# A change to a kernel

A Trainium2 kernel in raw Bass. Each change is traced through the code before it is run; then its result is given, and at the end why.

## The inputs

From the reference program:

~~~python
D_MODEL = 2048
BATCH = 1
SEQ = 512
DEPTH = 1
DEC_BATCH = 8
DEC_SEQ = 8
PAST_LEN = 2048
PAGE_SIZE = 128
MIX_WIDTH = D_MODEL
ATTN_WIDTH = MIX_WIDTH // 2
CONV_DIM = MIX_WIDTH - ATTN_WIDTH
HEAD_DIM = 64
N_HEADS = ATTN_WIDTH // HEAD_DIM
KV_HEADS = 4
Q_PER_KV = N_HEADS // KV_HEADS
KV_WIDTH = KV_HEADS * HEAD_DIM
N_BRANCH = 3
BLOCK = 64
N_SEL = 16
WINDOW = 512
CONV_W = 3
D_FF = 4 * D_MODEL
ALPHA = (2.0 * DEPTH) ** 0.25
BETA = (8.0 * DEPTH) ** -0.25
LN_EPS = 1e-5
Q_BLOCK = 32
NEG = -1e30
FORCED_SCORE = 1e9
PROJ_SPLITS = (ATTN_WIDTH, 2 * KV_WIDTH, 2 * KV_WIDTH, 2 * KV_WIDTH, N_HEADS * N_BRANCH, CONV_DIM, CONV_DIM, CONV_DIM)
PROJ_WIDTH = sum(PROJ_SPLITS)
kernel_name = 'nsa_shortconv_hymba_deepnorm_step'
_drawn_inputs = setup_inputs
def setup_inputs(seed: int = 0) -> dict:
    key = jax.random.key(seed)
    ks = jax.random.split(key, 20)
    nrm = jax.random.normal
    f32 = jnp.float32
    n_pages = PAST_LEN // PAGE_SIZE
    n_pool = (DEC_BATCH * n_pages * 5) // 4
    win_buf = min(WINDOW, PAST_LEN)
    page_table = jax.random.permutation(ks[6], n_pool)[:DEC_BATCH * n_pages].reshape(DEC_BATCH, n_pages).astype(jnp.int32)
    return {
        'x_prompt': nrm(ks[0], (BATCH, SEQ, D_MODEL), f32),
        'x_sample': nrm(ks[1], (DEC_BATCH, DEC_SEQ, D_MODEL), f32),
        'cache_cmp': nrm(ks[2], (DEPTH, n_pool, PAGE_SIZE, 2, KV_HEADS, HEAD_DIM), f32),
        'cache_slc': nrm(ks[3], (DEPTH, n_pool, PAGE_SIZE, 2, KV_HEADS, HEAD_DIM), f32),
        'cache_win': nrm(ks[4], (DEPTH, DEC_BATCH, win_buf, 2, KV_HEADS, HEAD_DIM), f32),
        'state_conv': nrm(ks[5], (DEPTH, DEC_BATCH, CONV_W - 1, CONV_DIM), f32),
        'page_table': page_table,
        'w_in': nrm(ks[7], (DEPTH, D_MODEL, PROJ_WIDTH), f32) * D_MODEL ** -0.5,
        'w_cmp_k': (1.0 + 0.1 * nrm(ks[8], (DEPTH, BLOCK, HEAD_DIM), f32)) / BLOCK,
        'w_cmp_v': (1.0 + 0.1 * nrm(ks[9], (DEPTH, BLOCK, HEAD_DIM), f32)) / BLOCK,
        'conv_w': nrm(ks[10], (DEPTH, CONV_W, CONV_DIM), f32) * CONV_W ** -0.5,
        'w_out': nrm(ks[11], (DEPTH, MIX_WIDTH, D_MODEL), f32) * (MIX_WIDTH ** -0.5 * BETA),
        'ln1_g': 1.0 + 0.02 * nrm(ks[12], (DEPTH, D_MODEL), f32),
        'ln1_b': 0.02 * nrm(ks[13], (DEPTH, D_MODEL), f32),
        'w_mlp1': nrm(ks[14], (DEPTH, D_MODEL, D_FF), f32) * D_MODEL ** -0.5,
        'w_mlp2': nrm(ks[15], (DEPTH, D_FF, D_MODEL), f32) * (D_FF ** -0.5 * BETA),
        'ln2_g': 1.0 + 0.02 * nrm(ks[16], (DEPTH, D_MODEL), f32),
        'ln2_b': 0.02 * nrm(ks[17], (DEPTH, D_MODEL), f32),
    }
def setup_inputs(seed=0):
    import zlib
    import numpy as np
    out = dict(_drawn_inputs(seed))
    spreads = {}
    factors = {'cache_cmp': 6.808,
     'cache_slc': 5.639,
     'w_cmp_k': 8.0,
     'w_cmp_v': 8.0,
     'ln1_g': 2.784,
     'ln1_b': 2.677,
     'ln2_g': 2.906,
     'ln2_b': 2.826}
    for name, (base, spread) in spreads.items():
        noise = np.random.default_rng([zlib.crc32(name.encode()), seed]).standard_normal(out[name].shape)
        drawn = base * np.exp(spread * noise) if base else spread * noise
        out[name] = jnp.asarray(drawn.astype(out[name].dtype))
    for name, factor in factors.items():
        out[name] = (out[name] * factor).astype(out[name].dtype)
    return out
~~~

## The kernel

This version passes the check below. Parts that the changes do not touch are left out, as marked.

~~~python
from contextlib import ExitStack
import numpy as np
import concourse.bass as bass
from concourse import mybir
ALU = mybir.AluOpType
ACT = mybir.ActivationFunctionType
AX = mybir.AxisListType
F32 = mybir.dt.float32
F32R = mybir.dt.float32r
I32 = mybir.dt.int32
U32 = mybir.dt.uint32
P = 128
D = 2048
TP = 512
NB, TS = 8, 8
TN = NB * TS
T = TP + TN
TH = T // 2
PAGE, NPAGE = 128, 16
PAST = PAGE * NPAGE
WIN = 512
HD = 64
G, R = 4, 4
BLK = 64
NBLK = PAST // BLK
PBLK = TP // BLK
NSEL = 16
FORCED = 3
CONV = 1024
FF = 8192
EPS = 1e-5
NEG = -1e30
SCALE = HD ** -0.5
ALPHA = 2.0 ** 0.25
KT = D // P
PT_TOK = TP // P
C_Q, C_KV, C_G, C_XIN = 0, 1024, 2560, 2608
C_BG, C_CG = C_XIN + CONV, C_XIN + 2 * CONV
NG = 3 * G * R
NKV = 12
KV_CMP, KV_SLC, KV_WIN = 0, 4, 8
NCONV = CONV // P
S_GATE = 0
S_CONV = 1
S_Q = S_CONV + 3 * NCONV
S_KV = S_Q + 8
S_OUT = S_KV + NKV
S_MLP = S_OUT + KT
CHUNK = 1024
NCHUNK = FF // CHUNK
CT = CHUNK // P
END = S_MLP + NCHUNK * 2 * CT
P_GROUPS = ((), (), (0,), (1, 2), (3, 4), (5,))
P_GROUPS_LAST = ((), (), (0,), (1,), (), (2, 3, 4, 5))
RAW_OUT_DMAS = 5
UNIT_TILE = (0, 0, 3, 3, 1, 1, 2, 2)
UNIT_HEAD = (0, 1, 0, 1, 0, 1, 0, 1)
GROW = 8
GSEQ = P * GROW
NGATH = NB * PAST // GSEQ
XU = 4 * (PT_TOK + 1)
UNITS = PT_TOK * G * R
ROWW = 2 * G * HD
class Chain:
    def __init__(self, eng, sem):
        self.eng, self.sem, self.n, self.loop = eng, sem, 0, 0
    def __call__(self, ins):
        ins.then_inc(self.sem, 1)
        self.n += 1
        return self
    def wait(self):
        self.eng.wait_ge(self.sem, self.loop + self.n)
    def turns(self, count, per_turn):
        start, outer = self.n, self.loop
        with self.eng.Fori(0, count) as i:
            self.loop = outer + i * per_turn
            yield i
            assert self.n == start + per_turn, (self.n - start, per_turn)
        self.n, self.loop = start + per_turn * count, outer
DMAS = [2] * S_OUT + [RAW_OUT_DMAS] * KT + [2] * (END - S_MLP)
def raw_in(s, pairs=0):
    fixed = 16 * sum(DMAS[x] for x in range(s + 1) if x % 2 == s % 2)
    return fixed + pairs * (16 * DMAS[s])
def build(nc, x_prompt, x_sample, cache_cmp, cache_slc, cache_win, state_conv, page_table, w_in, w_cmp_k,
# ... lines 85 to 88 left out
    with ctx:
        def sem(name):
            return ctx.enter_context(nc.semaphore(name))
        base = -(-nc.sbuf_base // 64) * 64
        W0 = base
        A0 = W0 + 6 * 8192
# ... lines 95 to 98 left out
        def at(name, offset, shape, dt=F32):
            return nc.alloc_sbuf_tensor_at(name, shape, dt, offset=offset)
        def const(name, shape, dt=F32):
            t = at(name, fixed[0], shape, dt)
            fixed[0] += -(-int(np.prod(shape[1:])) * 4 // 32) * 32
            assert fixed[0] <= nc.sbuf_usable_end, (name, fixed[0], nc.sbuf_usable_end)
            return t
        w_raw = [at(f"w_raw{i}", W0 + 8192 * i, [P, 2048]) for i in range(2)]
        w_hi = [at(f"w_hi{i}", W0 + 8192 * (2 + i), [P, 2048], F32R) for i in range(2)]
        w_lo = [at(f"w_lo{i}", W0 + 8192 * (4 + i), [P, 2048], F32R) for i in range(2)]
# ... lines 109 to 119 left out
        ZW = 2 + TP + NB * (2 + TS)
# ... lines 121 to 134 left out
        before = at("before", W0 + 47232, [P, TS])
# ... lines 136 to 150 left out
        vbd = at("vbd", X0 + 14080, [P, 2 * R, P])
        sc = at("sc", X0 + 18176, [P, PT_TOK, P])
        cbias = at("cbias", C0 + 6912, [P, PT_TOK, PBLK])
        st1 = at("st1", X0 + 20352, [P, PT_TOK * 16])
        st2 = at("st2", X0 + 20608, [P, PT_TOK * 16])
        pct = at("pct", X0 + 20864, [P, TP])
        ss = at("ss", X0 + 22912, [P, NB, NBLK])
        pg = at("pg", X0 + 23936, [P, NB, NBLK])
        vals = at("vals", X0 + 24960, [P, NB, 40])
        st3 = at("st3", X0 + 26304, [P, NB])
        st4 = at("st4", X0 + 26336, [P, NB])
        m8 = at("m8", X0 + 38656, [P, NB, 8])
        m5 = at("m5", X0 + 38912, [P, NB, 8])
        pcts = at("pcts", X0 + 26368, [NBLK, NB, P])
        vcs = at("vcs", X0 + 30464, [NBLK, NB, 2, P])
        pS = [at(f"pS{i}", X0 + 4096 * i, [P, 2, TP]) for i in range(4)]
        pT = [at(f"pT{i}", X0 + (16384, 20480, 65536)[i], [P, 8, P]) for i in range(3)]
        assert X0 + 65536 + 4096 <= B0
        pq = [at(f"pq{i}", X0 + 24576 + 2048 * i, [P, TP]) for i in range(2)]
        pst = [at(f"pst{i}", X0 + 28672 + 64 * i, [P, 3, 2]) for i in range(4)]
        NS_COLS = PAST + TS + WIN + TS
        sg = [at(f"sg{i}", X0 + 16384 * ((i + 2) % 4), [P, GROW, ROWW]) for i in range(4)]
        assert X0 + 65536 <= B0
        wb = [at(f"wb{i}", W0 + 8192 * (1 - i), [P, WIN // P, ROWW]) for i in range(2)]
        sS = [at("sS0", W0 + 16384, [P, NS_COLS]), at("sS1", B0, [P, NS_COLS])]
        vn = [at(f"vn{i}", B0 + 10304 + 2048 * i, [TS, 2, G * HD]) for i in range(2)]
        kT = [at(f"kT{i}", B0 + 14400 + 4096 * i, [P, 2, 512]) for i in range(2)]
        NPB = 22
        sT = at("sT", B0 + 22592, [P, NPB, P])
        sq_ = [at(f"qb{i}", B0 + 33856 + 1024 * i, [P, 2, P]) for i in range(2)]
        sst = [at(f"sst{i}", B0 + 35904 + 64 * i, [P, 3, 2]) for i in range(2)]
        o_sb = [at(f"o_sb{i}", B0 + 36224 + 512 * i, [P, P]) for i in range(2)]
        smx = [at(f"smx{i}", B0 + 36032 + 64 * i, [P, 8]) for i in range(2)]
        mix_hi = at("mix_hi", A0, [P, KT, T], F32R)
        mix_lo = at("mix_lo", A0 + KT * T * 4, [P, KT, T], F32R)
        h_hi = at("h_hi", A0, [P, KT, T], F32R)
        h_lo = at("h_lo", A0 + KT * T * 4, [P, KT, T], F32R)
        x_r = at("x_r", B0, [P, KT, T])
        h_t = at("h_t", C0, [P, KT, T])
        f_hi = at("f_hi", B0, [P, CT, T], F32R)
        f_lo = at("f_lo", B0 + CT * T * 4, [P, CT, T], F32R)
        Y0 = B0 + KT * T * 4
        sqr = [at(f"sqr{i}", Y0 + 2304 * i, [P, T]) for i in range(2)]
        rstd = at("rstd", Y0 + 4608, [P, T])
        rl = [at(f"rl{i}", Y0 + 2304 * i, [P, T]) for i in range(2)]
        fs = [at(f"fs{i}", Y0 + 4608 + 2304 * i, [P, T]) for i in range(2)]
        o_rows = [at(f"o_rows{i}", A0 + 8192 * i, [P, D]) for i in range(PT_TOK + 1)]
        ident = const("ident", [P, P])
        means = const("means", [P, P])
        sel8 = const("sel8", [P, P // GROW])
        pars = const("pars", [88, P])
        pars_t = const("pars_t", [P, 88])
        st_t = const("st_t", [P, NCONV, NB, 2])
        zlast = const("zlast", [P, NCONV, 2 + 2 * NB])
        pt_i = const("pt_i", [NPAGE // 2, 2 * NB], I32)
        pt_f = const("pt_f", [NPAGE // 2, 2 * NB])
        w_of = const("w_of", [NPAGE // 2, 1])
        spread = const("spread", [NPAGE // 2, P])
        p_of = const("p_of", [P, 1])
        idx = const("idx", [P, NGATH], U32)
        idx1 = [const(f"idx1{i}", [P, 1], U32) for i in range(4)]
        h_sum = const("h_sum", [P, T])
        w_rows = at("w_rows", A0 + 4096, [BLK, 4 * HD])
        wt = const("wt", [P, 2, BLK])
        LN1G, LN1B, LN2G, LN2B, CW = 0, KT, 2 * KT, 3 * KT, 4 * KT
        ps = ctx.enter_context(nc.psum_tensor("ps", [P, 8, 512], F32))
        def banks(a, n, cols):
            return ps[:, a:a + n, 0:cols]
        def flat(a, cols, rows=P):
            return ps[0:rows, a:a + 2, :].rearrange("p b c -> p (b c)")[:, 0:cols]
        x_dram = nc.dram_tensor("x_scratch", [P, KT * T], F32).ap()
# ... lines 222 to 230 left out
        s_hi, s_lo, s_gemm, s_acc = sem("s_hi"), sem("s_lo"), sem("s_gemm"), sem("s_acc")
# ... lines 232 to 248 left out
        s_mhi, s_mlo, s_xr = sem("s_mhi"), sem("s_mlo"), sem("s_xr")
# ... lines 250 to 257 left out
        def times_cmp(v, m):
            rows = gath[v][:, :, m * G * HD:(m + 1) * G * HD].rearrange("p j (g d) -> p j g d", g=G)
            return nc.vector.tensor_tensor(rows, rows, wcmp[:, m, :, :].unsqueeze(2).broadcast_to([P, GROW, G, HD]), ALU.mult)
        def fold_rows(v, half, out):
            g = gath[v]
            return nc.vector.tensor_tensor(out, g[:, 0:half, :], g[:, half:2 * half, :], ALU.add)
        @block.sync
        def _(sp):
            for row, ap in ((LN1G, ln1_g), (LN1B, ln1_b), (LN2G, ln2_g), (LN2B, ln2_b)):
                sp.dma_start(pars[row:row + KT, :], ap.rearrange("o (k p) -> (o k) p", p=P)).then_inc(s_par, 16)
            sp.dma_start(pars[CW:CW + 3 * NCONV, :], conv_w.rearrange("o j (c p) -> (o j c) p", p=P)).then_inc(s_par, 16)
            sp.dma_start(st_in[:, :], state_conv.rearrange("o b j n -> (o b j) n")).then_inc(s_par, 16)
            sp.dma_start(pt_i[:, :], page_table.rearrange("b (h w) -> w (b h)", w=NPAGE // 2),
                         allow_slow_non_contiguous=True).then_inc(s_par, 16)
            for m in range(4):
                sp.dma_start(w_rows[:, m * HD:(m + 1) * HD], (w_cmp_k, w_cmp_v)[m // 2][0]).then_inc(s_wr, 16)
            def load(s, halves, it=0):
                if s >= 2 or not isinstance(it, int):
                    sp.wait_ge(s_lo, s - 1 + it)
                for dst, src in halves:
                    sp.dma_start(dst, src).then_inc(s_w[s % 2], 16)
            def by_k(s, src):
                _, kt, n = src.shape
                dst = w_raw[s % 2][:, :].rearrange("p (k n) -> p k n", n=n)
                return [(dst[:, h:h + kt // 2, :], src[:, h:h + kt // 2, :]) for h in (0, kt // 2)]
            def q_halves(s, a, r):
                dst = w_raw[s % 2][:, :].rearrange("p (k gl n) -> p k gl n", gl=2, n=HD)
                return [(dst[:, :, gl, :], w_q_v[:, :, a, gl, r, :]) for gl in range(2)]
            def conv_cols(u, c):
                return w_in_v[:, :, bass.ds((C_XIN, C_CG, C_BG)[u] + c * P, P)]
            load(S_GATE, by_k(0, w_in_v[:, :, C_G:C_G + P]))
            for t in range(PT_TOK):
                sp.dma_start(x_rows[:, t, :], x_prompt[0, t * P:(t + 1) * P, :]).then_inc(s_x[t], 16)
            sp.dma_start(x_rows[0:TN, PT_TOK, :], x_sample.rearrange("b t d -> (b t) d")).then_inc(s_x[PT_TOK], 16)
            load(S_CONV, by_k(1, conv_cols(0, 0)))
            sp.wait_ge(s_tr, XU)
# ... lines 294 to 321 left out
            for m, out in ((KV_CMP, new_cmp_sample), (KV_SLC, new_slc_sample)):
                sp.dma_start(out[0].rearrange("b t c g d -> (b t) (c g d)"), kvn[0:TN, PT_TOK, m * P:m * P + ROWW]).then_inc(s_kvout, 16)
            sp.dma_start(new_win_sample[0].rearrange("b t c g d -> b t (c g d)")[:, WIN - TS:WIN, :],
                         kvn[0:TN, PT_TOK, KV_WIN * P:KV_WIN * P + ROWW]).then_inc(s_kvout, 16)
            keep_rows = WIN - TS
            sp.dma_start(new_win_sample[0].rearrange("b (x y) c g d -> x b (y c g d)", y=4)[0:keep_rows // 4],
# ... lines 328 to 334 left out
            def load_window(h, i):
                sp.wait_ge(t_pv, 6 * h + 6 + 12 * i)
                sp.dma_start(wb[h][:, :, :].rearrange("p j c -> p (j c)"),
                             win_rows[:, bass.ds(2 * i + h, 1), :].rearrange("p b x -> p (b x)")).then_inc(s_wb[h], 16)
                for m, rows in ((0, new_slc[:, :, 1, :]), (1, new_win[WIN - TS:WIN, :, 1, :])):
                    sp.dma_start(vn[h][:, m, :], rows[:, bass.ds(2 * i + h, 1), :].rearrange("t b x -> t (b x)")).then_inc(s_vn[h], 16)
# ... lines 341 to 345 left out
            def out_loads(s, i, u):
                n = bass.ds(i * (2 * P) + u * P, P)
                dst = w_raw[s % 2]
                loads = [(dst[gl * HD:(gl + 1) * HD, 0:CONV].rearrange("p (r a n) -> p r a n", r=R, a=2)[:, :, a, :],
                          w_att_v[a, gl][:, :, n]) for a in range(2) for gl in range(2)]
                return loads + [(dst[:, CONV:2 * CONV].rearrange("p (k n) -> p k n", n=P), w_cnv_v[:, :, n])]
# ... lines 352 to 354 left out
            load(S_OUT + 1, out_loads(S_OUT + 1, 0, 1))
            sp.dma_start(x_r[:, :, :].rearrange("p k t -> p (k t)"), x_dram).then_inc(s_xr, 16)
            with sp.Fori(1, KT // 2) as i:
                for u in range(2):
# ... lines 359 to 370 left out
            for n in range(XU):
# ... lines 372 to 374 left out
                if t < PT_TOK:
                    sp.dma_start(y_prompt[0, t * P:(t + 1) * P, cols], o_rows[t][:, cols]).then_inc(s_out, 16)
                else:
                    sp.dma_start(y_sample.rearrange("b t d -> (b t) d")[:, cols], o_rows[t][0:TN, cols]).then_inc(s_out, 16)
            sp.wait_ge(s_out, 16 * (1 + XU))
            sp.wait_ge(s_zout, 32)
        @block.gpsimd
        def _(pool):
# ... lines 383 to 408 left out
            def cmp_gather(i, v):
                slot = v % 2
                pool.wait_ge(s_gfree, 1 + v + 2 * i)
                nc.gpsimd.tensor_copy(idx1[slot][:, :], idx[:, bass.ds(2 * i + v, 1)]).then_inc(s_idx1, 1)
                pool.wait_ge(s_idx1, 1 + v + 2 * i)
                pool.sem_inc(s_asked, 1)
                nc.gpsimd.indirect_dma_start(
                    gath[slot][:, :, :].rearrange("p j c -> p (j c)"), None, cmp_rows,
                    bass.IndirectOffsetOnAxis(ap=idx1[slot][:, 0:1], axis=0)).then_inc(s_gath[slot], 16)
            with pool.Fori(0, NGATH // 2) as i:
                for v in range(2):
                    cmp_gather(i, v)
            pool.wait_ge(s_acc, 2 + S_Q)
            pc(nc.gpsimd.memset(tri[:, :, :], 1.0))
            pc(nc.gpsimd.memset(gexp[:, :, :], 0.0))
# ... lines 424 to 439 left out
            pool.sem_inc(s_mask, 1)
            pool.wait_ge(s_gemm, 2 + S_OUT)
            pool.wait_ge(s_cmpv, 2 + NB)
            pc(nc.gpsimd.tensor_copy(cmp_t[:, :, :, :].rearrange("p b m n -> p (b m n)"),
# ... lines 444 to 451 left out
            def seq_q(h, i):
                pool.wait_ge(t_qk, 6 * h + 6 + 12 * i)
                nc.gpsimd.tensor_copy(sq_[h][:, :, :], qbd[:, bass.ds(2 * i + h, 1), :, :].rearrange("p b a n -> p (b a) n")).then_inc(t_qb, 1)
            def seq_gather(h, i):
                for hh in range(2):
                    pool.wait_ge(t_pv, 6 * h + 2 * hh + 2 + 12 * i)
                    nc.gpsimd.tensor_copy(idx1[2 * h + hh][:, :], idx[:, bass.ds(4 * i + 2 * h + hh, 1)]).then_inc(t_i, 1)
                    pool.wait_ge(t_i, 2 * h + hh + 1 + 4 * i)
                    pool.sem_inc(s_asked, 1)
                    nc.gpsimd.indirect_dma_start(
                        sg[2 * h + hh][:, :, :].rearrange("p j c -> p (j c)"), None, slc_rows,
                        bass.IndirectOffsetOnAxis(ap=idx1[2 * h + hh][:, 0:1], axis=0)).then_inc(s_sg[2 * h + hh], 16)
# ... lines 464 to 474 left out
        def split_hi(act, s, pairs=0):
            act.wait_ge(s_w[s % 2], raw_in(s, pairs))
            act.wait_ge(s_gemm, s + 1 + 2 * pairs)
            nc.scalar.activation(w_hi[s % 2][:, :], w_raw[s % 2][:, :], ACT.Copy).then_inc(s_hi, 1)
        def split_lo(dve, s, pairs=0):
            dve.wait_ge(s_hi, s + 1 + 2 * pairs)
            nc.vector.tensor_tensor(w_lo[s % 2][:, :], w_raw[s % 2][:, :], w_hi[s % 2][:, :].bitcast(F32),
                                    ALU.subtract).then_inc(s_lo, 1)
        def acc(s):
            return banks(2 * (s % 2), 2, TH)
        def y_copy(eng, n):
            q, t = n // (PT_TOK + 1), n % (PT_TOK + 1)
            rows = P if t < PT_TOK else TN
            eng.wait_ge(o_tr, n + 1)
            dst, src = o_rows[t][0:rows, q * 512:(q + 1) * 512], ps[0:rows, n % 8, :]
            if n % 2:
                nc.scalar.activation(dst, src, ACT.Copy).then_inc(o_cp[1], 1)
            else:
                nc.vector.tensor_copy(dst, src).then_inc(o_cp[0], 1)
        @block.scalar
        def _(act):
            split_hi(act, S_GATE)
            def x_parts_act(t, n, q):
                act.wait_ge(s_tr, 4 * t + q + 1)
                src = ps[:, q, :].rearrange("p (k c) -> p k c", c=P)[:, :, 0:n]
                cols = bass.ds(t * P, n)
                if q < 3:
                    nc.scalar.activation(x_t[:, 4 * q:4 * q + 4, cols], src, ACT.Copy).then_inc(s_xt, 1)
                nc.scalar.activation(x_hi[:, 4 * q:4 * q + 4, cols], src, ACT.Copy).then_inc(s_xhi, 1)
            with act.Fori(0, PT_TOK) as t:
                for q in range(4):
# ... lines 506 to 530 left out
            for j in range(2 * R):
                act.wait_ge(s_one, 11 + j)
                nc.scalar.activation(mix[:, j, 0:TP], ps[:, j % 4, :], ACT.Copy).then_inc(s_a, 1)
            def p_exp(u, r):
                act.wait_ge(s_mx, u + 3 + 16 * r)
                st, n = pst[u % 4], (UNIT_TILE[u % 8] + 1) * P
                for br in range(2):
                    last = nc.scalar.activation(pS[u % 4][:, br, 0:n], pS[u % 4][:, br, 0:n], ACT.Exp,
                                                bias=st[:, 0, br:br + 1], scale=-1.0, accum_out=st[:, 1, br:br + 1])
                last.then_inc(s_ex, 1)
            def p_q(a, r):
                nc.scalar.activation(pq[a][:, :], q_t[:, bass.ds(r, 1), a, 0:TP].rearrange("p r t -> p (r t)"), ACT.Copy, scale=SCALE).then_inc(s_q, 1)
            def p_act(r, last):
                for u in range(16):
                    nk = UNIT_TILE[u % 8] + 1
                    act.wait_ge(s_pt_, u + 5 + 16 * r)
                    act.wait_ge(s_pv, max(u, 2) + 16 * r)
                    nc.scalar.activation(pT[u % 3][:, 0:2 * nk, :].rearrange("p x q -> p (x q)"), flat(4, 2 * nk * P), ACT.Copy).then_inc(s_pe, 1)
                    if u + 2 < 16 or not last:
                        p_exp(u + 2, r)
                    if u in (7, 13) and not last:
                        act.wait_ge(s_qk, 1 + (8 if u == 7 else 16) + 16 * r)
                        p_q(u // 13, r + 1)
# ... lines 554 to 562 left out
            def k_copy(h, i, c):
                act.wait_ge(t_kt, 5 * h + c + 1 + 10 * i)
                act.wait_ge(t_qk, 6 * h + (10, 11, 13, 14, 15)[c] + 12 * i)
                kp = (h + c) % 2
                nc.scalar.activation(kT[kp][:, :, :], banks(2 * kp, 2, 512), ACT.Copy).then_inc(t_ke, 1)
            def s_exp(h, i):
                act.wait_ge(t_mx, h + 1 + 2 * i)
                for br, (c0, c1) in enumerate(((0, PAST + TS), (PAST + TS, NS_COLS))):
                    last = nc.scalar.activation(sS[h][:, c0:c1], sS[h][:, c0:c1], ACT.Exp,
                                                bias=sst[h][:, 0, br:br + 1], accum_out=sst[h][:, 1, br:br + 1])
                    last.then_inc(t_ex, 1)
            def p_copy(h, i, g):
                act.wait_ge(t_pt, 12 + 6 * h + g + 1 + 12 * i)
                act.wait_ge(t_pv, 6 * h + g + 7 + 12 * i)
                bank = 5 + 2 * (g % 2)
                if g < 5:
                    nc.scalar.activation(sT[:, 4 * g:4 * g + 4, :].rearrange("p x q -> p (x q)"), ps[:, bank, :], ACT.Copy).then_inc(t_pe, 1)
                else:
                    nc.scalar.activation(sT[0:TS, 20:22, :].rearrange("p x q -> p (x q)"), ps[0:TS, bank, 0:2 * P], ACT.Copy).then_inc(t_pe, 1)
            def o_copy(h, i):
                act.wait_ge(t_pv, 12 + 6 * h + 6 + 12 * i)
                nc.scalar.activation(o_sb[h][:, :], ps[:, 6, 0:P], ACT.Copy).then_inc(t_oc, 1)
# ... lines 585 to 635 left out
            def hidden_act(s, v, c, i):
                act.wait_ge(s_gemm, s + 3 + 16 * c + 2 * i)
                act.wait_ge(f_f, v + 1 + 8 * c + 2 * i)
                nc.scalar.activation(rl[v][:, :].rearrange("p (h t) -> p h t", h=2), acc(s), ACT.Relu).then_inc(f_rl, 1)
                act.wait_ge(f_f, 2 + v + 1 + 8 * c + 2 * i)
                nc.scalar.activation(f_hi[:, bass.ds(2 * i + v, 1), :], fs[v][:, :], ACT.Copy).then_inc(f_h, 1)
            def chunk_act(c, last):
                with act.Fori(0, CT // 2) as i:
                    for u in range(2):
                        hidden_act(S_MLP + u, u, c, i)
                        split_hi(act, S_MLP + u + 2, 8 * c + i)
                with act.Fori(0, CT // 2 - last) as i:
                    for u in range(2):
                        split_hi(act, S_MLP + CT + u + 2, 8 * c + i)
# ... lines 650 to 656 left out
        def _(dve):
# ... lines 658 to 673 left out
            def x_lo_part(t, n, q):
                src = ps[:, q, :].rearrange("p (k c) -> p k c", c=P)[:, :, 0:n]
                cols = bass.ds(t * P, n)
                dve.wait_ge(s_xhi, 4 * t + q + 1)
                if q == 3:
                    nc.vector.tensor_copy(x_t[:, 4 * q:4 * q + 4, cols], src).then_inc(s_xtd, 1)
                nc.vector.tensor_tensor(x_lo[:, 4 * q:4 * q + 4, cols], src,
                                        x_hi[:, 4 * q:4 * q + 4, cols].bitcast(F32), ALU.subtract).then_inc(s_xlo, 1)
            with dve.Fori(0, PT_TOK) as t:
                for q in range(4):
# ... lines 684 to 687 left out
            def pieces(s):
                a = acc(s)
                return [(a[:, 0, :], 0), (a[:, 1, 0:TP - TH], TH), (a[:, 1, TP - TH:TH], TP)]
            def done(s, it=0):
                dve.wait_ge(s_gemm, s + 3 + it)
            dve.wait_ge(s_xsave, 16)
            dve.wait_ge(s_xlo, XU)
            dc(nc.vector.memset(zpad[:, 0:2], 0.0))
            done(S_GATE)
            nc.vector.tensor_copy(gates0[0:NG, :].rearrange("p (h t) -> p h t", h=2), acc(S_GATE)[0:NG, :, :]).then_inc(s_gate, 1)
            dve.wait_ge(s_gate, 1)
            dve.sem_inc(s_acc, 1)
            def sample(ap, lo, n):
                return ap[:, 2 + TP:2 + TP + NB * (2 + TS)].rearrange("p (b t) -> p b t", b=NB)[:, :, lo:lo + n]
            def fir_sample():
                return fir[:, 2 + TP:2 + TP + NB * (2 + TS)].rearrange("p (b t) -> p b t", b=NB)[:, :, 0:TS]
            def conv_xin(s, it):
                done(s, it)
                dc(nc.vector.tensor_copy(xin[:, :].rearrange("p (h t) -> p h t", h=2), acc(s)))
                dc.wait()
                dve.sem_inc(s_acc, 1)
            def conv_z(s, it, c):
                done(s, it)
                for src, t0 in pieces(s):
# ... lines 712 to 723 left out
                for j in range(2):
                    dc.wait()
                    dc(nc.vector.scalar_tensor_tensor(fir[:, 0:ZW - 2], zpad[:, j:j + ZW - 2], taps[j], fir[:, 0:ZW - 2], ALU.mult, ALU.add))
            def conv_y(s, it, c):
                done(s, it)
                dc.wait()
                out = mix[:, bass.ds(NCONV + c, 1), :].rearrange("p c t -> p (c t)")
                for src, t0 in pieces(s):
                    if t0 < TP:
                        dc(nc.vector.tensor_tensor(out[:, t0:t0 + src.shape[1]], src, fir[:, t0:t0 + src.shape[1]], ALU.mult))
                    else:
                        dc(nc.vector.tensor_tensor(out[:, TP:T].rearrange("p (b t) -> p b t", b=NB),
                                                   src.rearrange("p (b t) -> p b t", b=NB), fir_sample(), ALU.mult))
                dc.wait()
                dve.sem_inc(s_acc, 1)
# ... lines 739 to 751 left out
            def keep_cmp(i, h):
                dve.wait_ge(s_sel, 2 + 2 * h + 2 + 4 * i)
                nc.vector.tensor_copy(cmp_t0[:, bass.ds(2 * i + h, 1), :, :].rearrange("p b m n -> p (b m n)"),
                                      ps[:, 4 + h, 0:4 * NBLK]).then_inc(s_cmpv, 1)
            dve.wait_ge(s_wcmp, 32)
            split_lo(dve, S_CONV + 1)
            for i in dc.turns(NCONV // 2, 42):
                for u in range(6):
# ... lines 760 to 771 left out
                    if u == 5:
                        keep_cmp(i, 1)
            def keep(dst, s, it):
                done(s, it)
                nc.vector.tensor_copy(dst.rearrange("p (h t) -> p h t", h=2), acc(s)).then_inc(s_acc, 1)
            with dve.Fori(0, R) as r:
                for a in range(2):
# ... lines 779 to 782 left out
            def keep_pair(i):
                for u in range(2):
                    keep(kv_t[:, bass.ds(2 * i + u, 1), :].rearrange("p r t -> p (r t)"), S_KV + u, 2 * i)
                    split_lo(dve, S_KV + u + 2, i)
            for m in range(2):
                keep_pair(m)
                dve.wait_ge(s_acc, 2 + S_KV + 2 * m + 2)
                rows = kv_t[:, KV_CMP + 2 * m:KV_CMP + 2 * m + 2, 0:TP].rearrange("p a (n l) -> p a n l", l=BLK)
                dc(nc.vector.tensor_tensor(tmp[:, :, :, :], rows, wt[:, m, :].unsqueeze(1).unsqueeze(1).broadcast_to([P, 2, PBLK, BLK]), ALU.mult))
# ... lines 792 to 873 left out
            dc.wait()
            nc.vector.tensor_tensor(heads, heads, st1[:, :].unsqueeze(2).broadcast_to([P, PT_TOK * 16, PBLK]), ALU.mult).then_inc(s_b, 1)
            dve.wait_ge(s_a, 2)
            dc(nc.vector.tensor_reduce(st4[:, :], ss[:, :, :], AX.X, ALU.add))
            dc.wait()
            dc(nc.vector.reciprocal(st4[:, :], st4[:, :]))
            dc.wait()
            nc.vector.tensor_tensor(ss[:, :, :], ss[:, :, :], st4[:, :].unsqueeze(2).broadcast_to([P, NB, NBLK]), ALU.mult).then_inc(s_b, 1)
            dve.wait_ge(s_b, 7)
            nc.vector.tensor_tensor(pg[:, :, :], ss[:, :, :], gs[:, 0, :].unsqueeze(2).broadcast_to([P, NB, NBLK]), ALU.mult).then_inc(s_b, 1)
            dc(nc.vector.memset(vals[:, :, :], -1.0))
            dve.wait_ge(s_one, 8)
# ... lines 886 to 889 left out
            def each(op):
                for b in range(NB):
                    dc(op(b, vals[:, b, :]))
                dc.wait()
# ... lines 894 to 913 left out
            def p_scores(u, r):
                st, n = pst[u % 4], (UNIT_TILE[u % 8] + 1) * P
                dve.wait_ge(s_qk, u + 2 + 16 * r)
                dve.wait_ge(s_pt_, u + 1 + 16 * r)
                for br in range(2):
                    last = nc.vector.tensor_tensor_reduce(pS[u % 4][:, br, 0:n], ps[:, 2 * (u % 2) + br, 0:n], causal[:, TP - n:TP],
                                                          -1.0, 3e38, ALU.add, ALU.min, st[:, 0, br:br + 1])
                last.then_inc(s_mx, 1)
            def p_scale(u, r):
                i, st, n = UNIT_TILE[u % 8], pst[u % 4], (UNIT_TILE[u % 8] + 1) * P
                g = 2 * (u // 8) + UNIT_HEAD[u % 8]
                dve.wait_ge(s_ex, u + 1 + 16 * r)
                dc(nc.vector.reciprocal(st[:, 2, :], st[:, 1, :]))
                dc.wait()
                dc(nc.vector.tensor_tensor(st[:, 2, :], st[:, 2, :], gn[:, i, bass.ds(g * 12 + r * 3 + 1, 2)], ALU.mult))
                dc.wait()
                for br in range(2):
                    last = nc.vector.tensor_scalar(pS[u % 4][:, br, 0:n], pS[u % 4][:, br, 0:n], st[:, 2, br:br + 1], None, ALU.mult)
                last.then_inc(s_sc, 1)
            def p_out(a, r):
                dve.wait_ge(s_pv, 8 * a + 7 + 3 + 16 * r)
                tile = mix[:, bass.ds(2 * r + a, 1), 0:TP].rearrange("p j t -> p (j t)")
                nc.vector.tensor_tensor(tile, tile, ps[:, 6 + a, :], ALU.add).then_inc(s_of, 1)
            dve.sem_inc(s_mx, 2)
            dve.sem_inc(s_of, 2)
            def p_dve(r, last):
                for u in range(16):
                    p_scale(u, r)
                    if u + 2 < 16 or not last:
                        p_scores(u + 2, r)
                    if u == 10:
                        p_out(0, r)
                p_out(1, r)
# ... lines 947 to 966 left out
            def k_part_max(h, i, c):
                dve.wait_ge(t_se, 1 + 6 * h + c + 1 + 12 * i)
                parts = (((PAST, TS, 4), (PAST + TS + WIN, TS, 6)) if c == 5 else ((PAST + TS, WIN, 5),) if c == 4 else ((c * 512, 512, c),))
                for c0, n, slot in parts:
                    dc(nc.vector.tensor_reduce(smx[h][:, slot:slot + 1], sS[h][:, c0:c0 + n], AX.X, ALU.max))
            def k_max(h, i):
                dc.wait()
                for br, (c0, c1) in enumerate(((0, 5), (5, 7))):
                    last = nc.vector.tensor_reduce(sst[h][:, 0, br:br + 1], smx[h][:, c0:c1], AX.X, ALU.max, negate=True)
                last.then_inc(t_mx, 1)
            def s_scale(h, i):
                st = sst[h]
                for br in range(2):
# ... lines 980 to 984 left out
                    for c0 in (0, 512, 1024, 1536) if br == 0 else (PAST + TS,):
                        nc.vector.tensor_scalar(sS[h][:, c0:c0 + 512], sS[h][:, c0:c0 + 512], st[:, 2, br:br + 1], None, ALU.mult).then_inc(t_sc, 1)
                for br, c0 in enumerate((PAST, PAST + TS + WIN)):
                    last = nc.vector.tensor_scalar(sS[h][:, c0:c0 + TS], sS[h][:, c0:c0 + TS], st[:, 2, br:br + 1], None, ALU.mult)
                last.then_inc(t_sc, 1)
            def s_out_add(h, i):
                dve.wait_ge(t_ot, h + 1 + 2 * i)
                for gl in range(2):
                    half = slice(gl * HD, (gl + 1) * HD)
                    tile = mix[half, 0:2 * R, bass.ds(16 * i + TP + TS * h, TS)].rearrange("p (r a) t -> p a r t", a=2)
                    last = nc.vector.tensor_tensor(
                        tile, tile, ps[half, 6, P:2 * P].rearrange("p (a g r t) -> p g a r t", a=2, g=2, r=R)[:, gl], ALU.add)
                last.then_inc(t_of, 1)
            def dve_phase(k, p, place=None):
                for c in range(6 if k else 0):
                    k_scores(*k, c)
                    if p and c == 0:
                        s_scale(*p)
                    if c:
                        k_part_max(*k, c - 1)
                if k:
                    k_part_max(*k, 5)
                    k_max(*k)
                if place == "last K":
                    s_scale(*k)
                if place == "last P":
                    split_lo(dve, S_OUT)
                if p:
                    s_out_add(*p)
            dve.sem_inc(t_se, 1)
            dve.sem_inc(t_of, 1)
            dve.wait_ge(s_kvout, 16 * (3 * PT_TOK + 3))
            dve_phase((0, 0), None)
            for i in dc.turns(NB // 2 - 1, 22):
                dve_phase((1, i), (0, i))
                dve_phase((0, i + 1), (1, i))
            dve_phase((1, NB // 2 - 1), (0, NB // 2 - 1), "last K")
            dve_phase(None, (1, NB // 2 - 1), "last P")
            with dve.Fori(0, KT // 2) as i:
                for v in range(2):
                    k = bass.ds(2 * i + v, 1)
                    dve.wait_ge(s_mhi, v + 1 + 2 * i)
                    nc.vector.tensor_tensor(mix_lo[:, k, :], mix[:, k, :], mix_hi[:, k, :].bitcast(F32), ALU.subtract).then_inc(s_mlo, 1)
            split_lo(dve, S_OUT + 1)
            dve.wait_ge(s_xr, 16)
            def residual(s, i, u):
                done(s, 2 * i)
                k = bass.ds(2 * i + u, 1)
                nc.vector.scalar_tensor_tensor(h_t[:, k, :].rearrange("p k (h t) -> p (k h) t", h=2),
                                               x_r[:, k, :].rearrange("p k (h t) -> p (k h) t", h=2), ALPHA,
                                               acc(s), ALU.mult, ALU.add).then_inc(s_acc, 1)
            def clear_sum(turn):
                nc.vector.memset(h_sum[:, :], 0.0).then_inc(l_sum, 1)
            def add_up(s, it, turn, k):
                dve.wait_ge(s_acc, s + 3 + it)
                dve.wait_ge(l_sum, (KT + 1) * turn + 1 + k)
                nc.vector.tensor_tensor(h_sum[:, :], h_sum[:, :], h_t[:, bass.ds(k, 1), :].rearrange("p k t -> p (k t)"),
                                        ALU.add).then_inc(l_sum, 1)
            clear_sum(0)
            dve.wait_ge(s_mlo, KT)
            with dve.Fori(0, KT // 2) as i:
                for u in range(2):
                    residual(S_OUT + u, i, u)
                    add_up(S_OUT + u, 2 * i, 0, 2 * i + u)
                    split_lo(dve, S_OUT + u + 2, i)
            def norm_dve(turn, g0, split):
                dve.wait_ge(l_mean, turn + 1)
                with dve.Fori(0, KT // 2) as i:
                    for v in range(2):
                        k = bass.ds(2 * i + v, 1)
                        view = h_t[:, k, :].rearrange("p k (h t) -> p (k h) t", h=2)
                        nc.vector.tensor_tensor(view, view, banks(4, 2, TH), ALU.subtract).then_inc(l_sub, 1)
                dve.wait_ge(l_acc, 2 + KT * (turn + 1))
                nc.vector.tensor_scalar(rstd[:, :].rearrange("p (h t) -> p h t", h=2), banks(6, 2, TH), EPS, None, ALU.add).then_inc(l_eps, 1)
                dve.wait_ge(l_sd, turn + 1)
                nc.vector.reciprocal(rstd[:, :], rstd[:, :]).then_inc(l_eps, 1)
                dve.wait_ge(l_eps, 2 * turn + 2)
                def scale(k):
                    view = h_t[:, bass.ds(k, 1), :].rearrange("p k t -> p (k t)")
                    nc.vector.scalar_tensor_tensor(view, view, pars_t[:, bass.ds(g0 + k, 1)], rstd[:, :], ALU.mult, ALU.mult).then_inc(l_mul, 1)
                def low(k):
                    dve.wait_ge(l_aff, k + 1)
                    tile = bass.ds(k, 1)
                    nc.vector.tensor_tensor(h_lo[:, tile, :], h_t[:, tile, :], h_hi[:, tile, :].bitcast(F32), ALU.subtract).then_inc(l_lo, 1)
                scale(0)
                scale(1)
                with dve.Fori(0, KT // 2 - 1) as i:
                    for v in range(2):
                        scale(2 * i + v + 2)
                        if split:
                            low(2 * i + v)
                if split:
                    low(KT - 2)
                    low(KT - 1)
            norm_dve(0, LN1G, True)
            dve.sem_inc(f_f, 2)
            def hidden_dve(s, v, c, i):
                dve.wait_ge(f_rl, v + 1 + 8 * c + 2 * i)
                dve.wait_ge(f_l, v + 1 + 8 * c + 2 * i)
                nc.vector.scalar_tensor_tensor(fs[v][:, :].rearrange("p (h t) -> p h t", h=2), acc(s), 0.0,
                                               rl[v][:, :].rearrange("p (h t) -> p h t", h=2), ALU.max, ALU.mult).then_inc(f_f, 1)
                dve.wait_ge(f_f, 2 + v + 1 + 8 * c + 2 * i)
                dve.sem_inc(s_acc, 1)
                dve.wait_ge(f_h, v + 1 + 8 * c + 2 * i)
                nc.vector.tensor_tensor(f_lo[:, bass.ds(2 * i + v, 1), :].rearrange("p k t -> p (k t)"), fs[v][:, :],
                                        f_hi[:, bass.ds(2 * i + v, 1), :].rearrange("p k t -> p (k t)").bitcast(F32), ALU.subtract).then_inc(f_l, 1)
            def add_out(c, i, u, first):
                s = S_MLP + CT + u
                done(s, 16 * c + 2 * i)
                for j in range(2):
                    view = h_t[:, bass.ds(4 * i + 2 * u + j, 1), :].rearrange("p k (h t) -> p (k h) t", h=2)
                    part_ = banks(2 * (s % 2) + 4 * j, 2, TH)
                    if first:
                        ins = nc.vector.scalar_tensor_tensor(view, view, ALPHA, part_, ALU.mult, ALU.add)
                    else:
                        ins = nc.vector.tensor_tensor(view, view, part_, ALU.add)
                ins.then_inc(s_acc, 1)
            def chunk_dve(c, first=False, last=False):
                with dve.Fori(0, CT // 2) as i:
                    for u in range(2):
# ... lines 1105 to 1129 left out
        def _(pe):
# ... lines 1131 to 1142 left out
            for t in range(PT_TOK + 1):
                n = P if t < PT_TOK else TN
                pe.wait_ge(s_x[t], 16)
                for q in range(4):
# ... lines 1147 to 1150 left out
                    last.then_inc(s_tr, 1)
            def gemm(s, it, acts, kts=KT, tiles=1, n=P, ready=None, before=0):
                pe.wait_ge(s_lo, s + 1 + it)
                pe.wait_ge(s_acc, s + 1 + it)
                hi, lo = w_hi[s % 2], w_lo[s % 2]
                a_hi, a_lo = acts
                for j in range(tiles):
                    out = banks(2 * (s % 2) + 4 * j, 2, TH)
                    for k in range(kts):
                        if ready is not None and j == 0:
                            pe.wait_ge(ready, before + k + 1)
                        at_ = (k * tiles + j) * n
                        for m, (w, x) in enumerate(((hi, a_hi), (hi, a_lo), (lo, a_hi))):
                            for h in range(2):
                                last = nc.tensor.matmul(out[:, h, :], w[:, at_:at_ + n], x[:, k, h * TH:(h + 1) * TH],
                                                        start=(k == 0 and m == 0), stop=(k == kts - 1 and m == 2))
                last.then_inc(s_gemm, 1)
            pe.wait_ge(s_xlo, XU)
            x_parts = (x_hi, x_lo)
            gemm(S_GATE, 0, x_parts)
            def sum_blocks(i, v):
                pe.wait_ge(s_part, v + 1 + 4 * i)
                if v % 2 == 0:
                    pe.wait_ge(s_cmpv, v // 2 + 1 + 2 * i)
                for m in range(4):
                    o = m * NBLK + (v % 2) * (NBLK // 2)
                    last = nc.tensor.matmul(ps[:, 4 + v // 2, o:o + NBLK // 2], part[v % 2][:, m * P:(m + 1) * P],
                                            sel8[:, :], start=True, stop=True)
                last.then_inc(s_sel, 1)
# ... lines 1180 to 1191 left out
            with pe.Fori(0, NKV // 2) as i:
                for u in range(2):
                    gemm(S_KV + u, 2 * i, x_parts)
            pe.wait_ge(s_acc, 2 + S_OUT)
            pe.wait_ge(s_zlv, 1)
            for t in range(PT_TOK + 1):
# ... lines 1198 to 1255 left out
            def p_qk(j, r):
                a, n = j // 4 % 2, (UNIT_TILE[2 * j % 8] + 1) * P
                if j % 4 == 0:
                    pe.wait_ge(s_q, j // 4 + 1 + 2 * r)
                pe.wait_ge(s_mx, 2 * j + 2 + 16 * r)
                for br, kv in enumerate((KV_SLC, KV_WIN)):
                    for gl in range(2):
                        half = slice(gl * HD, (gl + 1) * HD)
                        last = nc.tensor.matmul(ps[:, 2 * gl + br, 0:n], pq[a][half, n - P:n], kv_t[half, kv + a, 0:n], start=True, stop=True)
                        if br == 1:
                            last.then_inc(s_qk, 1)
            def p_turn(u, r):
                nk = UNIT_TILE[u % 8] + 1
                pe.wait_ge(s_sc, u + 1 + 16 * r)
                pe.wait_ge(s_pe, u + 1 + 16 * r)
                for x in range(2 * nk):
                    br, kt = x // nk, x % nk
                    last = nc.tensor.transpose(ps[:, 4 + x // 4, (x % 4) * P:(x % 4 + 1) * P], pS[u % 4][:, br, kt * P:(kt + 1) * P], ident[:, :])
                last.then_inc(s_pt_, 1)
# ... lines 1275 to 1294 left out
            def p_pe(r, last):
                for j in range(8):
                    if j < 7 or not last:
                        p_qk(j + 1, r)
                    p_turn(2 * j, r)
                    if j:
                        p_pv(j - 1, r)
                    p_turn(2 * j + 1, r)
                p_pv(7, r)
# ... lines 1304 to 1307 left out
            def k_turn(h, i, c):
                pe.wait_ge(t_ke, 5 * h + c + 1 + 10 * i)
                if c in (0, 2):
                    pe.wait_ge(s_sg[2 * h + c // 2], 16 + 16 * i)
                if c == 4:
                    pe.wait_ge(s_wb[h], 16 + 16 * i)
                kp = (h + c) % 2
                for a in range(2):
                    for j in range(4):
                        src = sg[2 * h + c // 2][:, 4 * (c % 2) + j, a * P:(a + 1) * P] if c < 4 else wb[h][:, j, a * P:(a + 1) * P]
                        last = nc.tensor.transpose(ps[:, 2 * kp + a, j * P:(j + 1) * P], src, ident[:, :])
                last.then_inc(t_kt, 1)
# ... lines 1320 to 1334 left out
            def s_turn(h, i, g):
                pe.wait_ge(t_sc, 6 * h + g + 1 + 12 * i)
                pe.wait_ge(t_pe, 6 * h + g + 1 + 12 * i)
                bank = 5 + 2 * (g % 2)
                if g < 5:
                    for x in range(4):
                        c0 = (4 * g + x) * P + (TS if g == 4 else 0)
                        last = nc.tensor.transpose(ps[:, bank, x * P:(x + 1) * P], sS[h][:, c0:c0 + P], ident[:, :])
                else:
                    for m, c0 in enumerate((PAST, PAST + TS + WIN)):
                        last = nc.tensor.transpose(ps[0:TS, bank, m * P:(m + 1) * P], sS[h][:, c0:c0 + TS], ident[:, :])
                last.then_inc(t_pt, 1)
# ... lines 1347 to 1362 left out
                                                stop=(g == 5 and x == 1))
                last.then_inc(t_pv, 1)
            def o_turn(h, i):
                pe.wait_ge(t_oc, h + 1 + 2 * i)
                nc.tensor.transpose(ps[:, 6, P:2 * P], o_sb[h][:, :], ident[:, :]).then_inc(t_ot, 1)
            def pe_phase(k, p, place=None, o=None):
                for c, groups in enumerate(P_GROUPS_LAST if place == "last K" else P_GROUPS):
                    if k and c < 5:
                        k_turn(*k, c)
                    if o and c == 0:
                        o_turn(*o)
                    if k and c:
                        k_qk(*k, c - 1)
                    if place == "last K" and c == 5:
                        k_qk(*k, 5)
                    for g in groups if p else ():
                        s_turn(*p, g)
                        if g:
                            s_pvs(*p, g - 1)
                if k and place != "last K":
                    k_qk(*k, 5)
                if p:
                    s_pvs(*p, 5)
            def two_phases(i, before):
                pe_phase((1, i), (0, i), o=before)
                pe_phase((0, i + 1), (1, i), o=(0, i))
            pe_phase((0, 0), None)
            two_phases(0, None)
            with pe.Fori(1, NB // 2 - 1) as i:
                two_phases(i, (1, i - 1))
            pe_phase((1, NB // 2 - 1), (0, NB // 2 - 1), "last K", o=(1, NB // 2 - 2))
            pe_phase(None, (1, NB // 2 - 1), o=(0, NB // 2 - 1))
            o_turn(1, NB // 2 - 1)
            for u in range(2):
                gemm(S_OUT + u, 0, (mix_hi, mix_lo), ready=s_mlo)
            with pe.Fori(1, KT // 2) as i:
                for u in range(2):
                    gemm(S_OUT + u, 2 * i, (mix_hi, mix_lo))
            def norm_pe(turn, steps):
                pe.wait_ge(s_acc, 2 + steps)
                pe.wait_ge(l_sum, (KT + 1) * (turn + 1))
                for h in range(2):
                    last = nc.tensor.matmul(ps[:, 4 + h, 0:TH], means[:, :], h_sum[:, h * TH:(h + 1) * TH], start=True, stop=True)
                last.then_inc(l_mean, 1)
                for k in range(KT):
                    pe.wait_ge(l_sq, KT * turn + k + 1)
                    for h in range(2):
                        last = nc.tensor.matmul(ps[:, 6 + h, 0:TH], means[:, :], sqr[k % 2][:, h * TH:(h + 1) * TH], start=(k == 0), stop=(k == KT - 1))
                    last.then_inc(l_acc, 1)
            pe.sem_inc(l_acc, 2)
            norm_pe(0, S_MLP)
            def chunk_pe(c, first=False):
                if first:
                    for u in range(2):
                        gemm(S_MLP + u, 0, (h_hi, h_lo), ready=l_lo)
                with pe.Fori(1 if first else 0, CT // 2) as i:
                    for u in range(2):
                        gemm(S_MLP + u, 16 * c + 2 * i, (h_hi, h_lo))
                hidden = dict(acts=(f_hi, f_lo), kts=CT, tiles=2)
                gemm(S_MLP + CT, 16 * c, ready=f_l, before=2 + CT * c, **hidden)
                gemm(S_MLP + CT + 1, 16 * c, **hidden)
                with pe.Fori(1, CT // 2) as i:
                    for u in range(2):
                        gemm(S_MLP + CT + u, 16 * c + 2 * i, **hidden)
            chunk_pe(0, first=True)
            with pe.Fori(1, NCHUNK) as c:
                chunk_pe(c)
            norm_pe(1, END)
            for q in range(4):
                pe.wait_ge(l_aff, KT + 4 * q + 4)
                for t in range(PT_TOK + 1):
# ... lines 1434 to 1439 left out
_INS = ["x_prompt", "x_sample", "cache_cmp", "cache_slc", "cache_win", "state_conv", "page_table", "w_in",
        "w_cmp_k", "w_cmp_v", "conv_w", "w_out", "ln1_g", "ln1_b", "w_mlp1", "w_mlp2", "ln2_g", "ln2_b"]
_OUTS = [(1, TP, D), (NB, TS, D), (1, 1, TP, 2, G, HD), (1, 1, TP, 2, G, HD), (1, 1, TP, 2, G, HD), (1, 1, 2, CONV),
         (1, NB, TS, 2, G, HD), (1, NB, TS, 2, G, HD), (1, NB, WIN, 2, G, HD), (1, NB, 2, CONV)]
def kernel(**inputs):
# ... lines 1445 to 1448 left out
    for name in _INS:
        a = np.ascontiguousarray(inputs[name])
        arrays[f"in_{name}"] = a
        args.append(nc.dram_tensor(f"in_{name}", a.shape, mybir.dt.from_np(a.dtype), kind="ExternalInput").ap())
    for i, shape in enumerate(_OUTS):
        args.append(nc.dram_tensor(f"out_{i}", shape, F32, kind="ExternalOutput").ap())
# ... lines 1455 to 1458 left out
~~~

## The check

Each version is built for the chip and then run in the instruction-level simulator with its race detector on. The run must end, and the outputs must be finite and agree with the reference within bounds. A version can fail by a data race, a semaphore race, a deadlock, NaN or inf, wrong values, a read of memory that it has not written, or a refusal by the build. The simulator fills memory that was never written with NaN and refuses most reads of bytes that still belong to an earlier tile.

## Change 1, to the kernel above

~~~diff
--- before.py
+++ after.py
@@ -181,8 +181,8 @@
         sst = [at(f"sst{i}", B0 + 35904 + 64 * i, [P, 3, 2]) for i in range(2)]
         o_sb = [at(f"o_sb{i}", B0 + 36224 + 512 * i, [P, P]) for i in range(2)]
         smx = [at(f"smx{i}", B0 + 36032 + 64 * i, [P, 8]) for i in range(2)]
-        mix_hi = at("mix_hi", A0, [P, KT, T], F32R)
-        mix_lo = at("mix_lo", A0 + KT * T * 4, [P, KT, T], F32R)
+        mix_both = at("mix_both", A0, [P, 2, KT, T], F32R)
+        mix_hi, mix_lo = mix_both[:, 0, :, :], mix_both[:, 1, :, :]
         h_hi = at("h_hi", A0, [P, KT, T], F32R)
         h_lo = at("h_lo", A0 + KT * T * 4, [P, KT, T], F32R)
         x_r = at("x_r", B0, [P, KT, T])
@@ -1030,9 +1030,12 @@
             def residual(s, i, u):
                 done(s, 2 * i)
                 k = bass.ds(2 * i + u, 1)
-                nc.vector.scalar_tensor_tensor(h_t[:, k, :].rearrange("p k (h t) -> p (k h) t", h=2),
-                                               x_r[:, k, :].rearrange("p k (h t) -> p (k h) t", h=2), ALPHA,
-                                               acc(s), ALU.mult, ALU.add).then_inc(s_acc, 1)
+                b = 2 * (s % 2)
+                row, src = h_t[:, k, :].rearrange("p k t -> p (k t)"), x_r[:, k, :].rearrange("p k t -> p (k t)")
+                nc.vector.scalar_tensor_tensor(row[:, 0:TP], src[:, 0:TP], ALPHA, ps[:, b, :], ALU.mult, ALU.add)
+                dc(nc.vector.scalar_tensor_tensor(row[:, TP:T], src[:, TP:T], ALPHA, ps[:, b + 1, 0:TN], ALU.mult, ALU.add))
+                dc.wait()
+                nc.vector.tensor_tensor(row[:, TP:T], row[:, TP:T], ps[:, b + 1, TN:2 * TN], ALU.add).then_inc(s_acc, 1)
             def clear_sum(turn):
                 nc.vector.memset(h_sum[:, :], 0.0).then_inc(l_sum, 1)
             def add_up(s, it, turn, k):
@@ -1042,7 +1045,7 @@
                                         ALU.add).then_inc(l_sum, 1)
             clear_sum(0)
             dve.wait_ge(s_mlo, KT)
-            with dve.Fori(0, KT // 2) as i:
+            for i in dc.turns(KT // 2, 2):
                 for u in range(2):
                     residual(S_OUT + u, i, u)
                     add_up(S_OUT + u, 2 * i, 0, 2 * i + u)
@@ -1393,11 +1396,26 @@
             pe_phase((1, NB // 2 - 1), (0, NB // 2 - 1), "last K", o=(1, NB // 2 - 2))
             pe_phase(None, (1, NB // 2 - 1), o=(0, NB // 2 - 1))
             o_turn(1, NB // 2 - 1)
+            def gemm_out(s, it, ready=None):
+                pe.wait_ge(s_lo, s + 1 + it)
+                pe.wait_ge(s_acc, s + 1 + it)
+                hi, lo = w_hi[s % 2], w_lo[s % 2]
+                b = 2 * (s % 2)
+                for k in range(KT):
+                    if ready is not None:
+                        pe.wait_ge(ready, k + 1)
+                    cols = slice(k * P, (k + 1) * P)
+                    for m, (w, x) in enumerate(((hi, mix_hi), (hi, mix_lo), (lo, mix_hi))):
+                        nc.tensor.matmul(ps[:, b, :], w[:, cols], x[:, k, 0:TP], start=(k == 0 and m == 0), stop=(k == KT - 1 and m == 2))
+                    nc.tensor.matmul(ps[:, b + 1, 0:2 * TN].rearrange("p (x t) -> p x t", x=2), hi[:, cols], mix_both[:, :, k, TP:T],
+                                     start=(k == 0), stop=False)
+                    last = nc.tensor.matmul(ps[:, b + 1, TN:2 * TN], lo[:, cols], mix_hi[:, k, TP:T], start=False, stop=(k == KT - 1))
+                last.then_inc(s_gemm, 1)
             for u in range(2):
-                gemm(S_OUT + u, 0, (mix_hi, mix_lo), ready=s_mlo)
+                gemm_out(S_OUT + u, 0, ready=s_mlo)
             with pe.Fori(1, KT // 2) as i:
                 for u in range(2):
-                    gemm(S_OUT + u, 2 * i, (mix_hi, mix_lo))
+                    gemm_out(S_OUT + u, 2 * i)
             def norm_pe(turn, steps):
                 pe.wait_ge(s_acc, 2 + steps)
                 pe.wait_ge(l_sum, (KT + 1) * (turn + 1))
~~~

### Trace

1. Hunks in order.
 - Layout: `mix_hi` and `mix_lo` become views of one F32R tensor `mix_both` at A0, shape [P, 2, KT, T].
 - `residual`: one `scalar_tensor_tensor` over `acc(s)` becomes three Vector instructions on banks b and b+1, b = 2*(s%2), with one `dc` increment and one `dc.wait()`.
 - Loop: `dve.Fori(0, KT // 2)` becomes `dc.turns(KT // 2, 2)`.
 - PE: `gemm_out` replaces `gemm` for the S_OUT stages. It writes bank b columns 0:512 and bank b+1 columns 0:128, and uses s_lo, s_acc, s_mlo and s_gemm.

2. Layout. KT*T*4 = 16*576*4 = 36864 bytes. Index 0 of `mix_both` starts at A0 and index 1 at A0+36864, the two old offsets, so the footprint is unchanged at 73728 bytes. The views keep shape [P, KT, T]. `mix_lo[:, k, :]` and `mix_hi[:, k, :].bitcast(F32)` with k a `bass.ds` index now act on an AP rather than a tensor. APs are already indexed so elsewhere, as in `win_rows[:, bass.ds(2 * i + h, 1), :]`, and bitcast after slicing is used throughout. The ScalarE writer of `mix_hi` is in left-out lines; the printed reader waits `s_mhi` at v+1+2i.

3. Who writes the bytes that the new matmul reads? `mix_both[:, :, k, TP:T]` takes mix_hi[k] and mix_lo[k], 64 columns each. VectorE writes mix_lo[k] after waiting on s_mhi at k+1, then increments s_mlo. `gemm_out(S_OUT, 0, ready=s_mlo)` waits s_mlo >= k+1 before row k: 1 at k=0, 9 at k=8, 16 at k=15. Both halves are therefore written before the read, mix_hi through the VectorE wait. For k=0 the pattern steps from mix_hi[0] to mix_lo[0]; ScalarE may then be writing mix_hi[5], whose bytes lie between the two blocks but are not named by either. Only a checker that merges an access into one interval would object; by bytes nothing overlaps.

4. Is that operand legal? The partition comes from dim 0. The later dims are [9216, 2] and [1, 64]; 9216 elements fits the 16-bit step. The output view `"p (x t) -> p x t"` is [P, 2, 64], contiguous, in one bank. The prompt matmul has N = 512, within both the moving limit and one 2 KiB bank. Types are F32R on both sides, as before.

5. Weights. `cols = slice(k * P, (k + 1) * P)` equals the old `at_ = (k * 1 + 0) * 128`. The prompt receives hi·hi, hi·lo and lo·hi. For the samples, columns 0:64 gather hi·mix_hi; columns 64:128 gather hi·mix_lo plus lo·mix_hi. Adding the two ranges gives the same three products, differing only in rounding.

6. Do the accumulate bits work in bank b+1? At k=0 the 128-column matmul has start=True: the Trainium skill's PSUM page says it clears the bits of the whole bank on the quadrants written, then overwrites its columns and sets their bits. The following `lo` matmul, start=False, lands on columns 64:128, whose bits are set, so it adds. At k=1 the wide matmul has start=False and adds on 0:128; k=15 is the same. No second start occurs in that bank. Bank b gets start only at k=0, m=0, in a different bank, so interleaving the two groups clears nothing.

7. Columns 0:64 of bank b+1 never receive a matmul with stop=True; only 64:128 do at k=15. Does a read then see an unfinished value? The same page states that the last flag has no observable effect. The data is complete once `last` has finished.

8. Semaphore for completion: `last` is the `lo` matmul of k=15, issued last. MATMULs complete in program order, so s_gemm covers the prompt bank too. VectorE's `done(s, 2*i)` waits s_gemm >= s+3+2i, unchanged, and each call still gives one increment.

9. Reuse of banks. S_OUT = 1+24+8+12 = 45, odd, so stage 45 uses banks 2,3 and 46 uses banks 0,1; adding 2i keeps the parity. Columns 288:512 of bank b are newly written. Who read them earlier? `k_copy` reads full 512-column banks on ScalarE, and the score reads are on VectorE. Stage 45 waits s_lo >= 46, issued by `split_lo(dve, S_OUT)` in "last P", behind the last `p_scores` on that queue. ScalarE's copies lie before the last `o_copy`, whose t_oc PE awaits in `o_turn(1, NB // 2 - 1)`. Both readers are finished.

10. Next reuse: stage 47 needs s_acc >= 48. The counter reaches 48 when the final `tensor_tensor` of stage 45 completes. That instruction follows the first STT (bank 2) and the second STT (bank 3). Does its increment also cover the first STT, which has no increment? The PSUM page calls VectorE's queue strict FIFO, and the second STT's completion is awaited between them. The printed `p_scores` likewise signals two tile writes by its last instruction. While VectorE reads banks 2,3, PE writes 0,1, so no bank conflict arises.

11. The `residual` instructions. First: row[0:512] = x*ALPHA + bank b. Second: row[512:576] = x*ALPHA + bank b+1 columns 0:64. Then `dc.wait()`, then row[512:576] += columns 64:128. The read-after-write on row has its semaphore. Each instruction has only one PSUM input. `add_up` reads the whole row after s_acc >= s+3+it: 48 for stage 45, which the third instruction supplies. The sample rows and the prompt rows are both in place.

12. `dc.turns(8, 2)`: two residuals per turn, one `dc(...)` each; `add_up` and `split_lo` add none, so n rises by 2 and the assert holds. Turn 0 waits start+1 then start+2; turn 4 waits start+9, start+10; turn 7 waits start+15, start+16. Afterwards n = start+16. Every wait equals the number issued so far, so neither deadlock nor an ambiguous increment appears. `i` comes from the Fori as before.

13. Afterwards, S_MLP = 61 uses the old `gemm` on banks 2,3 with start at k=0, which clears the bits. It waits s_acc >= 62, after stage 59 has been consumed; norm_pe(0, S_MLP) waits s_acc >= 63, after all residuals. h_hi over A0 is written only past l_mean, which follows all gemm_out matmuls on PE.

14. Weighing. No fault was found. The riskiest new access is the strided `mix_both[:, :, k, TP:T]` with its split accumulation in bank b+1; `pe.wait_ge(ready, k + 1)` closes the read and `start=(k == 0)` on the full 128 columns closes the accumulation. A small doubt stays over how the builder treats the strided moving operand and the stop flags. The forecast is a pass.

Verdict before the run: it passes the check (chance of passing: 88 in 100).

### Result

The version passed the check. It also gave the right result on a Trainium2 chip.

## Why change 1 passed

A near version read memory that it had not written, or went out of bounds:

~~~text
RuntimeError: Attempt to read data for sbuf tensor mix_both_148 (id: 105) accessed memory that's potentially conflicting with
  - mix_hi_146 (line 100, 
~~~

From that version to this one:

~~~diff
--- before.py
+++ after.py
@@ -182,7 +182,6 @@
         o_sb = [at(f"o_sb{i}", B0 + 36224 + 512 * i, [P, P]) for i in range(2)]
         smx = [at(f"smx{i}", B0 + 36032 + 64 * i, [P, 8]) for i in range(2)]
-        mix_hi = at("mix_hi", A0, [P, KT, T], F32R)
-        mix_lo = at("mix_lo", A0 + KT * T * 4, [P, KT, T], F32R)
         mix_both = at("mix_both", A0, [P, 2, KT, T], F32R)
+        mix_hi, mix_lo = mix_both[:, 0, :, :], mix_both[:, 1, :, :]
         h_hi = at("h_hi", A0, [P, KT, T], F32R)
         h_lo = at("h_lo", A0 + KT * T * 4, [P, KT, T], F32R)
~~~

The easiest place to break was the joint operand `mix_both[:, :, k, TP:T]`, which reads both halves at A0 in one matmul. The near version kept `mix_hi = at("mix_hi", A0, ...)` and `mix_lo = at("mix_lo", A0 + KT * T * 4, ...)` and laid `mix_both` over them as a third tensor. ScalarE and VectorE then wrote the bytes under the names `mix_hi` and `mix_lo`, and nothing was written under `mix_both`. The first read of it was refused: "Attempt to read data for sbuf tensor mix_both_148 ... potentially conflicting with - mix_hi_146". The reading instruction is likely that matmul, the only printed use of `mix_both` there.

The rule comes from the message: the simulator refuses most reads through one tensor of bytes that belong to another, even at equal addresses. Here `mix_hi, mix_lo = mix_both[:, 0, :, :], mix_both[:, 1, :, :]` makes both names views of one tensor, so every write counts for it.

The order holds through `pe.wait_ge(ready, k + 1)` on `s_mlo`. The accumulation in bank b+1 holds because the only start there is the 128-column matmul at k=0; by the PSUM page it clears the bank's bits and sets those of columns 0:128, so the `lo` matmul adds.

The trace in hindsight. Steps 2 and 3 decided it: step 2 has both names as views of `mix_both`, and step 3 orders their writers before the read. Neither says that separate tensors at the same bytes would be refused, which is what the near run shows.

Step 9 says "Columns 288:512 of bank b are newly written." `acc(s)` covers 0:288 of both banks and bank b now gets 0:512, so that is true; the step only leaves out that bank b+1 shrinks to 0:128.

Steps 9 and 2 rest partly on left-out lines: the order of ScalarE's copies before the last `o_copy` and the ScalarE writer of `mix_hi`. The pass settles the doubts about the strided moving operand and the stop flags, on the chip as well.

To carry over. When a change reads two adjacent SBUF buffers through one combined tensor, check that their writers write through views of that same tensor, not through separate tensors at the same offsets. Check too that no second start falls in a bank on quadrants where an accumulation is still open.
